# A change to a kernel

A Trainium2 kernel in Tile. Each change is traced through the code before it is run; then its result is given, and at the end why.

## The inputs

From the reference program:

~~~python
D_MODEL = 1024
BATCH = 1
SEQ = 256
DEPTH = 2
ATT_GROUPS = ((128, 1), (512, 4), (2048, 16))
ATT_HEADS_PER_GROUP = 4
ATT_HEAD_DIM = 64
ATT_HEADS = len(ATT_GROUPS) * ATT_HEADS_PER_GROUP
ATT_WIDTH = ATT_HEADS * ATT_HEAD_DIM
ATT_OUT_WIDTH = ATT_HEADS_PER_GROUP * ATT_HEAD_DIM
ROPE_THETA = 10000.0
SG_CHUNK = 128
SG_GROUPS = 6
SG_WIDTH = 768
SG_GROUP_DIM = SG_WIDTH // SG_GROUPS
ML_HEADS = 4
ML_HEAD_DIM = 192
ML_WIDTH = ML_HEADS * ML_HEAD_DIM
ML_CHUNK = 128
ML_CONV = 4
N_BRANCH = 3
IN_SIZES = (ATT_WIDTH, ATT_WIDTH, ATT_WIDTH, SG_WIDTH, SG_WIDTH, 2 * ML_WIDTH, ML_WIDTH, ML_WIDTH, ML_HEADS, ML_HEADS, N_BRANCH * D_MODEL)
N_IN = 9992
F_GATE_OFFSET = 6148
D_FF = 2816
N_EXPERTS = 8
TOP_K = 2
D_FF_EXPERT = 2816
N_DENSE = (DEPTH + 1) // 2
N_MOE = DEPTH // 2
LN_EPS = 1e-5
kernel_name = 'hybrid_dilated_gmlp_mlstm_moe_deepnorm'
~~~

The reference program's inputs, by name, type and shape:

~~~text
x: float32 [1, 256, 1024]
positions: int32 [1, 256]
w_in: float32 [2, 1024, 9992]
b_in: float32 [2, 9992]
conv_w: float32 [2, 4, 1536]
conv_b: float32 [2, 1536]
sg_ln_g: float32 [2, 768]
sg_ln_b: float32 [2, 768]
sg_w: float32 [2, 6, 128, 128]
sg_b: float32 [2, 6, 128]
w_br_a: float32 [2, 256, 1024]
w_br_b: float32 [2, 768, 1024]
w_br_c: float32 [2, 768, 1024]
w_out: float32 [2, 1024, 1024]
ln_g: float32 [2, 2, 1024]
ln_b: float32 [2, 2, 1024]
ffn_w1: float32 [1, 1024, 2816]
ffn_w3: float32 [1, 1024, 2816]
ffn_w2: float32 [1, 2816, 1024]
router_w: float32 [1, 1024, 8]
router_b: float32 [1, 8]
moe_w1: float32 [1, 8, 1024, 2816]
moe_w3: float32 [1, 8, 1024, 2816]
moe_w2: float32 [1, 8, 2816, 1024]
~~~

## The kernel

This version passes the check below. Parts that the changes do not touch are left out, as marked.

~~~python
import math
from contextlib import ExitStack
import numpy as np
import concourse.bass as bass
import concourse.tile as tile
from concourse import mybir
F32 = mybir.dt.float32
F32R = mybir.dt.float32r
BF16 = mybir.dt.bfloat16
I32 = mybir.dt.int32
U32 = mybir.dt.uint32
AF = mybir.ActivationFunctionType
OP = mybir.AluOpType
AX = mybir.AxisListType.X
PSUM = bass.MemoryType.PSUM
P = 128
NT = 2
D = 1024
KD = D // P
NIN = 9992
DFF = 2816
KF = DFF // P
NE = 8
ALPHA = 4.0 ** 0.25
EPS = 1e-5
NEG = -1e30
C_AQ, C_AK, C_AV, C_BU, C_BV = 0, 768, 1536, 2304, 3072
C_QK, C_CV, C_CO, C_IF, C_G = 3840, 5376, 6144, 6912, 6920
W_RAW, W_H, W_L = 7, 3, 3
N6, N3 = 9, 4
LEAD = 300
WCOLS, W0COLS = (1024, 1024, 768), (1024, 1024, 256)
HEAVY, H = 4, P // 2
URGENT = 4000
LINE = 128
def bcast(ap, n=P):
    return bass.AP(tensor=ap.tensor, offset=ap.offset, ap=[[0, n], [1, ap.shape[-1]]])
class Net:
    def __init__(self, tc, ctx, a):
        self.tc, self.nc, self.a = tc, tc.nc, a
        self.sb = ctx.enter_context(tc.tile_pool(name="sb", bufs=1))
        self.ps = ctx.enter_context(tc.tile_pool(name="ps", bufs=1, space=PSUM))
        self.ph = None
        self.uid = 0
    def _t(self, pool, tag, shape, dt, bufs):
        self.uid += 1
        name = f"{tag}_{self.uid}"
        n = int(np.prod(shape[1:]))
        q = LINE // (2 if dt == BF16 else 4)
        if n % q == 0 or pool is self.ps:
            return pool.tile(shape, dt, name=name, tag=tag, bufs=bufs)
        flat = pool.tile([shape[0], -(-n // q) * q], dt, name=name, tag=tag, bufs=bufs)[:, :n]
        if len(shape) == 2:
            return flat
        ax = [f"a{i}" for i in range(len(shape) - 1)]
        return flat.rearrange(f"p ({' '.join(ax)}) -> p {' '.join(ax)}", **dict(zip(ax[1:], shape[2:])))
    def t(self, tag, shape, dt=F32, bufs=1):
        return self._t(self.sb, tag, shape, dt, bufs)
    def p(self, tag, shape, dt=F32, bufs=1):
        return self._t(self.ph, tag, shape, dt, bufs)
    def m6(self, shape, dt=F32):
        return self.p("m6", shape, dt, N6)
    def m3(self, shape, dt=F32):
        return self.p("m3", shape, dt, N3)
    def e2(self, shape):
        return self.p("e2", shape, F32, 3)
    def sm(self, shape, dt=F32, bufs=6):
        return self.t(f"sm{int(np.prod(shape[1:]))}", shape, dt, bufs)
    def mm(self, shape):
        return self._t(self.ps, "mm", shape, F32, 4)
    def tr(self, shape):
        return self._t(self.ps, "tr", shape, F32, 4)
    def phase(self, name):
        net = self
        class Phase:
            def __enter__(s):
                s.cm = net.tc.tile_pool(name=name, bufs=1)
                net.ph = s.cm.__enter__()
            def __exit__(s, *e):
                net.ph = None
                return s.cm.__exit__(*e)
        return Phase()
    def weights(self, src, kk, n):
        nc = self.nc
        with self.tc.high_priority(LEAD):
            raw = self.t("raw", [P, kk, n], F32, W_RAW)
            nc.sync.dma_start(raw, src.rearrange("(k p) n -> p k n", p=P))
            h = self.t("wh", [P, kk, n], F32R, W_H)
            nc.scalar.copy(h, raw)
            lo = self.t("wl", [P, kk, n], F32R, W_L)
            nc.vector.tensor_tensor(lo, raw, h.bitcast(F32), OP.subtract)
        return h, lo
    def wchunk(self, w, c0, n):
        kk = 4 if n > 256 else 8
        out = []
        for k0 in range(0, KD, kk):
            h, lo = self.weights(w[k0 * P:(k0 + kk) * P, c0:c0 + n], kk, n)
            out += [(h[:, j, :], lo[:, j, :]) for j in range(kk)]
        return out
    def mac(self, ps, xh, xl, wh, wl, first, last):
        nc = self.nc
        nc.tensor.matmul(ps, xh, wh, start=first, stop=False)
        nc.tensor.matmul(ps, xl, wh, start=False, stop=False)
        nc.tensor.matmul(ps, xh, wl, start=False, stop=last)
    def gemm(self, ps, X, ws, k0=0, first=True, last=True):
        xh, xl = X
        n = len(ws)
        for j, (wh, wl) in enumerate(ws):
            self.mac(ps, xh[:, k0 + j, :], xl[:, k0 + j, :], wh, wl, first and j == 0, last and j == n - 1)
    def split(self, h, lo, src):
        self.nc.scalar.copy(h, src)
        self.nc.vector.tensor_tensor(lo, src, h.bitcast(F32), OP.subtract)
    def tsplit(self, src, n, h, lo):
        nc = self.nc
        for b0 in range(0, n, 4):
            nb = min(4, n - b0)
            pt = self.tr([P, nb, P])
            for b in range(nb):
                nc.tensor.transpose(pt[:, b, :], src[:, (b0 + b) * P:(b0 + b + 1) * P], self.ident)
            self.split(h[:, b0:b0 + nb, :], lo[:, b0:b0 + nb, :], pt)
    def const(self, name, shape, dt=F32):
        return self.t(name, shape, dt)
    def identity(self):
        nc = self.nc
        self.ones = self.const("ones", [P, P])
        nc.gpsimd.memset(self.ones, 1.0)
        self.ident = self.const("ident", [P, P])
        nc.gpsimd.affine_select(self.ident, self.ones, pattern=[[1, P]], compare_op=OP.is_equal, fill=0.0,
                                base=0, channel_multiplier=-1)
    def consts(self):
        nc, a, c = self.nc, self.a, self.const
        self.mhalf = c("mhalf", [P, 1])
        nc.gpsimd.memset(self.mhalf, -0.5)
        dist = self.m3([P, P], I32)
        nc.gpsimd.iota(dist, pattern=[[-1, P]], base=1024, channel_multiplier=1)
        self.mdiag = c("mdiag", [P, 3, P], BF16)
        self.moff = c("moff", [P, 3, P], BF16)
        md = self.m3([P, P], I32)
        mf = self.m3([P, P])
        nc.vector.memset(self.mdiag[:, 0, :], 0.0)
        nc.vector.memset(self.moff[:, 0, :], 0.0)
        for g, dil in ((1, 4), (2, 16)):
            nc.vector.tensor_scalar(md, dist, dil - 1, None, op0=OP.bitwise_and)
            nc.vector.tensor_copy(mf, md)
            nc.vector.tensor_scalar(self.moff[:, g, :], mf, 0.5, NEG, op0=OP.is_gt, op1=OP.mult)
            nc.vector.tensor_copy(self.mdiag[:, g, :], self.moff[:, g, :])
        for g in range(3):
            nc.gpsimd.affine_select(self.mdiag[:, g, :], self.mdiag[:, g, :], pattern=[[-1, P]],
                                    compare_op=OP.is_ge, fill=NEG, base=0, channel_multiplier=1)
        nc.gpsimd.affine_select(self.moff[:, 0, :], self.moff[:, 0, :], pattern=[[1, P]],
                                compare_op=OP.is_ge, fill=NEG, base=0, channel_multiplier=-1)
        self.mml = c("mml", [P, 2 * P], BF16)
        nc.vector.memset(self.mml, 0.0)
        nc.gpsimd.affine_select(self.mml[:, :P], self.mml[:, :P], pattern=[[1, P]], compare_op=OP.is_ge,
                                fill=-NEG, base=0, channel_multiplier=-1)
        fr = self.m3([P, 64])
        for i in range(32):
            f = float(np.float32(10000.0 ** (-i * (2.0 / 64))))
            nc.gpsimd.memset(fr[:, i:i + 1], f)
            nc.gpsimd.memset(fr[:, i + 32:i + 33], f)
        self.cos = c("cos", [P, NT, 32])
        self.sin = c("sin", [P, NT, 32])
# ... lines 163 to 169 left out
        for t in range(NT):
            pi = self.sm([P, 1], I32)
            nc.sync.dma_start(pi, bass.AP(tensor=pos.tensor, offset=pos.offset + t * P, ap=[[1, P], [1, 1]]))
            pf = self.sm([P, 1])
            nc.vector.tensor_copy(pf, pi)
            an = self.m3([P, 64])
            nc.vector.tensor_scalar(an, fr, pf, None, op0=OP.mult)
            k = self.m3([P, 64])
            nc.vector.tensor_scalar(k[:, :32], an[:, :32], 1 / tau, None, op0=OP.mult)
            nc.vector.tensor_scalar(k[:, 32:], an[:, 32:], 1 / tau, 0.25, op0=OP.mult, op1=OP.add)
            ki = self.m3([P, 64], I32)
            nc.vector.tensor_copy(ki, k)
            kf = self.m3([P, 64])
            nc.vector.tensor_copy(kf, ki)
            for cc in (c1, c2, c3):
                nx = self.m3([P, 64])
                nc.vector.scalar_tensor_tensor(nx, kf, -cc, an, op0=OP.mult, op1=OP.add)
                an = nx
            nc.vector.tensor_scalar(an[:, 32:], an[:, 32:], math.pi / 2, None, op0=OP.add)
            nc.vector.tensor_scalar(an, an, lim, -lim, op0=OP.min, op1=OP.max)
            nc.scalar.activation(self.sin[:, t, :], an[:, :32], AF.Sin)
            nc.scalar.activation(self.cos[:, t, :], an[:, 32:], AF.Sin)
            nc.vector.tensor_scalar(self.nsin[:, t, :], self.sin[:, t, :], -1.0, None, op0=OP.mult)
    def columns(self, l):
        nc, a = self.nc, self.a
        rows = self.m3([66, P])
        nc.sync.dma_start(rows[0:48, :], a["conv_w"][l].rearrange("j (c p) -> (j c) p", p=P))
        nc.sync.dma_start(rows[48:60, :], a["conv_b"][l].rearrange("(c p) -> c p", p=P))
        nc.sync.dma_start(rows[60:66, :], a["sg_b"][l])
        pt = self.tr([P, 66])
        nc.tensor.transpose(pt, rows, self.ident[:66, :66])
        cols = self.p("cols", [P, 66], F32, 1)
        nc.vector.tensor_copy(cols, pt)
        return cols
    def layer_norm(self, x, n, g, b):
        nc = self.nc
        step = n // 2
        st = self.sm([P, 2, 6])
        for i in range(2):
            nc.vector.bn_stats(st[:, i, :], x[:, i * step:(i + 1) * step])
        mv = self.sm([P, 2])
        nc.vector.bn_aggr(mv, st.rearrange("p a b -> p (a b)"))
        v = self.sm([P, 1])
        nc.gpsimd.tensor_scalar(v, mv[:, 1:2], EPS, None, op0=OP.add)
        r = self.sm([P, 1])
        nc.gpsimd.tensor_tensor(r, v, self.mhalf, OP.pow)
        nc.vector.scalar_tensor_tensor(x, x, mv[:, 0:1], g, op0=OP.subtract, op1=OP.mult)
        nc.vector.scalar_tensor_tensor(x, x, r, b, op0=OP.mult, op1=OP.add)
    def xsplit(self, x):
        h = self.t("xh", [P, KD, P], F32R, 2)
        lo = self.t("xl", [P, KD, P], F32R, 2)
        self.tsplit(x, KD, h, lo)
        return h, lo
    def add(self, gen):
        self.side.append(gen)
    def pump(self, n=1):
        while n and self.side:
            try:
                next(self.side[0])
                n -= 1
            except StopIteration:
                self.side.pop(0)
    def proj(self, w, bias, c0, n, X, evict):
        b = self.p("bias", [P, n], F32, 2)
        with self.tc.high_priority(LEAD):
            self.nc.sync.dma_start(b, bcast(bias[c0:c0 + n]))
        ws = self.wchunk(w, c0, n)
        for t in range(NT):
            ps = self.mm([P, n])
            self.gemm(ps, X[t], ws)
            evict(t, ps, b)
    def proj_add(self, w, bias, c0, n, X, dst):
        self.proj(w, bias, c0, n, X,
                  lambda t, ps, b: self.nc.vector.tensor_tensor(dst[:, t, :], ps, b, OP.add))
    def conv(self, src, dst, s, cols):
        nc = self.nc
        for c in range(6):
# ... lines 247 to 253 left out
            if c % 3 == 2:
                nc.scalar.activation(dst[:, c - 2:c + 1, :], dst[:, c - 2:c + 1, :], AF.Silu)
                yield
    def mlstm(self, qT, kT, v, og, gi, yT):
        nc = self.nc
        r4 = lambda: self.p("r4", [4, NT * P], F32, 5)
        pg = self.tr([4, 2, NT * P])
        for t in range(NT):
            for s in range(2):
                nc.tensor.transpose(pg[:, s, t * P:(t + 1) * P], gi[:, t, 4 * s:4 * s + 4], self.ident)
        e = r4()
        nc.scalar.activation(e, pg[:, 1, :], AF.Abs)
        nc.scalar.activation(e, e, AF.Exp, scale=-1.0)
        nc.scalar.activation(e, e, AF.Ln, bias=1.0)
        lf = r4()
        nc.vector.scalar_tensor_tensor(lf, pg[:, 1, :], 0.0, e, op0=OP.min, op1=OP.subtract)
        b = r4()
        nc.vector.tensor_tensor_scan(b, lf, lf, 0.0, OP.add, OP.bypass)
        A = r4()
        nc.vector.tensor_tensor(A, pg[:, 0, :], b, OP.subtract)
        G = r4()
        nc.vector.tensor_tensor_scan(G, A, A, 0.0, OP.max, OP.max)
        nm = r4()
        nc.vector.scalar_tensor_tensor(nm, b, -1.0, G, op0=OP.mult, op1=OP.subtract)
        pc = self.tr([P, NT, 2, 4])
        for t in range(NT):
            nc.tensor.transpose(pc[:, t, 0, :], A[:, t * P:(t + 1) * P], self.ident[:4, :4])
            nc.tensor.transpose(pc[:, t, 1, :], nm[:, t * P:(t + 1) * P], self.ident[:4, :4])
        col = self.p("col", [P, NT, 2, 4])
        nc.vector.tensor_copy(col[:, :, 0, :], pc[:, :, 0, :])
        nc.scalar.activation(col[:, :, 1, :], pc[:, :, 1, :], AF.Exp)
        yield
        sc = 192 ** -0.5
        yc = self.m6([P, NT, 768])
        def weigh(h):
            r0, blk = (0, 3 * h // 2) if h % 2 == 0 else (64, 3 * h // 2)
            pieces = [(0, P, blk), (0, 64, blk + 1)] if h % 2 == 0 else [(64, P, blk), (0, P, blk + 1)]
            pG = self.tr([P, NT * P])
            nc.tensor.matmul(pG, self.ident[:4, h:h + 1].to_broadcast([4, P]), G, start=True, stop=True)
            pS = self.tr([P, 3, P])
            for sb_, n0 in ((0, 0), (1, P)):
                o = pS[:, 0:2, :] if sb_ == 0 else pS[:, 2, :]
                for j, (p0, p1, bk) in enumerate(pieces):
                    nc.tensor.matmul(o, kT[p0:p1, bk, sb_ * P:(sb_ + 1) * P], qT[p0:p1, bk, n0:], start=j == 0,
                                     stop=j == 1)
            E = self.e2([P, 3, P])
            nc.vector.scalar_tensor_tensor(E[:, 0:2, :].rearrange("p a b -> p (a b)"), pG, col[:, 0, 0, h:h + 1],
                                           self.mml, op0=OP.subtract, op1=OP.max)
            nc.vector.scalar_tensor_tensor(E[:, 2, :], pG[:, P:], col[:, 1, 0, h:h + 1], self.mml[:, :P],
                                           op0=OP.subtract, op1=OP.max)
            nc.scalar.activation(E, E, AF.Exp, scale=-1.0)
            nc.vector.scalar_tensor_tensor(E, pS, sc, E, op0=OP.mult, op1=OP.mult)
            return E
        def read(h, E):
            for t in range(NT):
                pn = self.tr([P, 193])
                if t == 0:
                    nc.tensor.matmul(pn, E[:, 0, :], v[:, 0, h, :], start=True, stop=True)
                else:
                    nc.tensor.matmul(pn, E[:, 1, :], v[:, 0, h, :], start=True, stop=False)
                    nc.tensor.matmul(pn, E[:, 2, :], v[:, 1, h, :], start=False, stop=True)
                dn = self.sm([P, 1])
                nc.vector.tensor_tensor(dn, pn[:, 192:193], col[:, t, 1, h:h + 1], OP.max)
                nc.vector.scalar_tensor_tensor(dn, pn[:, 192:193], -1.0, dn, op0=OP.mult, op1=OP.max)
                rd = self.sm([P, 1])
                nc.vector.reciprocal(rd, dn)
                ys = yc[:, t, h * 192:(h + 1) * 192]
                nc.vector.scalar_tensor_tensor(ys, pn[:, 0:192], rd, og[:, t, h * 192:(h + 1) * 192],
                                               op0=OP.mult, op1=OP.mult)
        E = weigh(0)
        yield
        for h in range(4):
            En = weigh(h + 1) if h < 3 else None
            read(h, E)
            E = En
            yield
        for t in range(NT):
            o = self.m6([P, 2, 6, P], F32R)
            self.tsplit(yc[:, t, :], 6, o[:, 0], o[:, 1])
            yT.append((o[:, 0], o[:, 1]))
            yield
    def rope(self, tok, dst):
        nc = self.nc
        for i in range(2):
            for t in range(NT):
                v = tok[:, t, 384 * i:384 * i + 384].rearrange("p (h s d) -> p h s d", s=2, d=32)
                cs = self.cos[:, t, None, None, :].to_broadcast([P, 6, 2, 32])
                r = self.e2([P, 6, 2, 32])
                nc.vector.tensor_tensor(r, v, cs, OP.mult)
                u = self.e2([P, 6, 2, 32])
                ns = self.nsin[:, t, None, :].to_broadcast([P, 6, 32])
                sn = self.sin[:, t, None, :].to_broadcast([P, 6, 32])
                nc.vector.tensor_tensor(u[:, :, 0, :], v[:, :, 1, :], ns, OP.mult)
                nc.vector.tensor_tensor(u[:, :, 1, :], v[:, :, 0, :], sn, OP.mult)
                nc.vector.tensor_tensor(r, r, u, OP.add)
                pt = self.tr([P, 3, P])
                rf = r.rearrange("p h s d -> p (h s d)")
                for b in range(3):
                    nc.tensor.transpose(pt[:, b, :], rf[:, b * P:(b + 1) * P], self.ident)
                nc.scalar.copy(dst[:, 3 * i:3 * i + 3, t * P:(t + 1) * P], pt)
                yield
    def attention(self, qT, kT, v, yT):
        nc = self.nc
        ya = self.p("ya", [P, NT, 256])
        sc = 64 ** -0.5
        def score(h, t):
            nk = t + 1
            s = self.m3([P, nk, 3, P])
            for kb in range(nk):
                ps = self.tr([P, 3, P])
                for g in range(3):
                    hd = g * 4 + h
                    r0 = (hd % 2) * 64
                    nc.tensor.matmul(ps[:, g, :], qT[r0:r0 + 64, hd // 2, t * P:(t + 1) * P],
                                     kT[r0:r0 + 64, hd // 2, kb * P:(kb + 1) * P], start=True, stop=True)
                nc.vector.tensor_tensor(s[:, kb], ps, self.mdiag if kb == t else self.moff, OP.add)
            sf = s.rearrange("p k g c -> p (k g c)")
            mx = self.sm([P, 1])
            nc.vector.tensor_reduce(mx, sf, AX, OP.max)
            nb = self.sm([P, 1])
            nc.vector.tensor_scalar(nb, mx, -sc, None, op0=OP.mult)
            den = self.sm([P, 1])
            nc.scalar.activation(sf, sf, AF.Exp, bias=nb, scale=sc, accum_out=den)
            rd = self.sm([P, 1])
            nc.vector.reciprocal(rd, den)
            return s, rd
        def value(h, t, s, rd):
            nk = t + 1
            pT = self.m3([P, nk, 3, P])
            for kb in range(nk):
                pt = self.tr([P, 3, P])
                for g in range(3):
                    nc.tensor.transpose(pt[:, g, :], s[:, kb, g, :], self.ident)
                nc.scalar.copy(pT[:, kb], pt)
            po = self.tr([P, 64])
            n = 0
            for kb in range(nk):
                for g in range(3):
                    hd = g * 4 + h
                    nc.tensor.matmul(po, pT[:, kb, g, :], v[:, kb, hd * 64:hd * 64 + 64],
                                     start=n == 0, stop=n == 3 * nk - 1)
                    n += 1
            nc.vector.tensor_scalar(ya[:, t, h * 64:h * 64 + 64], po, rd, None, op0=OP.mult)
        units = [(h, t) for t in range(NT) for h in range(4)]
        cur = score(*units[0])
        yield
        o = None
        for i, u in enumerate(units):
            nxt = score(*units[i + 1]) if i + 1 < len(units) else None
            value(*u, *cur)
            cur = nxt
            if i % 4 == 3:
                t = i // 4
                o = o or self.m6([P, NT, 2, 2, P], F32R)
                self.tsplit(ya[:, t, :], 2, o[:, t, 0], o[:, t, 1])
                yT.append((o[:, t, 0], o[:, t, 1]))
            yield
    def spatial(self, l, u, v, cols, yT):
        nc, a = self.nc, self.a
        gb = self.m6([P, 2, 768])
        nc.sync.dma_start(gb[:, 0, :], bcast(a["sg_ln_g"][l]))
        nc.sync.dma_start(gb[:, 1, :], bcast(a["sg_ln_b"][l]))
        sw = self.m3([P, 6, P])
        nc.sync.dma_start(sw, a["sg_w"][l].rearrange("g t s -> t g s"))
        nc.gpsimd.affine_select(sw, sw, pattern=[[0, 6], [-1, P]], compare_op=OP.is_ge, fill=0.0, base=0,
                                channel_multiplier=1)
        wT = self.m3([P, 6, P])
        for i in range(2):
            pt = self.tr([P, 3, P])
            for j in range(3):
                nc.tensor.transpose(pt[:, j, :], sw[:, 3 * i + j, :], self.ident)
            nc.scalar.copy(wT[:, 3 * i:3 * i + 3, :], pt)
        yield
        for t in range(NT):
            self.layer_norm(v[:, t, :], 768, gb[:, 0, :], gb[:, 1, :])
            yield
            for i in range(2):
                pm = self.tr([P, 3, P])
                for j in range(3):
                    g = 3 * i + j
                    nc.tensor.matmul(pm[:, j, :], wT[:, g, :], v[:, t, g * P:(g + 1) * P], start=True, stop=True)
                for j in range(3):
                    g = 3 * i + j
                    us = u[:, t, g * P:(g + 1) * P]
                    nc.vector.scalar_tensor_tensor(us, pm[:, j, :], cols[:, 60 + g:61 + g], us, op0=OP.add,
                                                   op1=OP.mult)
            yield
            o = self.m6([P, 2, 6, P], F32R)
            self.tsplit(u[:, t, :], 6, o[:, 0], o[:, 1])
            yT.append((o[:, 0], o[:, 1]))
            yield
    def lnrow_ffn(self):
        return self.p("lnb", [P, D], F32, 2)
    def lnrow_moe(self):
        return self.t("xl", [P, D], F32, 2)
    def lnrows(self, l, i):
        new = self.lnrow_moe if l and i else self.lnrow_ffn if i else (lambda: self.m6([P, D]))
        gb, bb = new(), new()
        self.nc.sync.dma_start(gb, bcast(self.a["ln_g"][l, i]))
        self.nc.sync.dma_start(bb, bcast(self.a["ln_b"][l, i]))
        return gb, bb
    def mixer(self, l, x, X):
        nc, a = self.nc, self.a
        w, bias = a["w_in"][l], a["b_in"][l]
        self.side = []
        ya, yb, yc = [], [], []
        cols = self.columns(l)
        conv = []
        for s in range(2):
            src = self.m6([P, 6, 3 + NT * P])
            nc.gpsimd.memset(src[:, :, 0:3], 0.0)
            for i in range(2):
                def ev(t, ps, b):
                    tok = self.e2([P, 384])
                    nc.vector.tensor_tensor(tok, ps, b, OP.add)
                    pt = self.tr([P, 3, P])
                    for j in range(3):
                        nc.tensor.transpose(pt[:, j, :], tok[:, j * P:(j + 1) * P], self.ident)
                    nc.scalar.copy(src[:, 3 * i:3 * i + 3, 3 + t * P:3 + (t + 1) * P], pt)
                self.proj(w, bias, C_QK + 768 * s + 384 * i, 384, X, ev)
                self.pump()
            dst = self.m6([P, 6, NT * P])
            conv.append(dst)
            self.add(self.conv(src, dst, s, cols))
        v = self.m6([P, NT, 4, 193])
        nc.vector.memset(v[:, :, :, 192:193], 1.0)
        for i in range(2):
            self.proj(w, bias, C_CV + 384 * i, 384, X,
                      lambda t, ps, b: nc.vector.tensor_tensor(
                          v[:, t, 2 * i:2 * i + 2, 0:192], ps.rearrange("p (h d) -> p h d", h=2),
                          b.rearrange("p (h d) -> p h d", h=2), OP.add))
            self.pump()
        og = self.m6([P, NT, 768])
        gi = self.p("gi", [P, NT, 8])
        for i in range(2):
            def ev(t, ps, b):
                d = og[:, t, 384 * i:384 * i + 384]
                nc.vector.tensor_tensor(d, ps[:, :384], b[:, :384], OP.add)
                nc.scalar.activation(d, d, AF.Sigmoid)
                if i:
                    nc.vector.tensor_tensor(gi[:, t, :], ps[:, 384:], b[:, 384:], OP.add)
            self.proj(w, bias, C_CO + 384 * i, 384 + 8 * i, X, ev)
            self.pump()
        self.add(self.mlstm(conv[0], conv[1], v, og, gi, yc))
        qk = []
        for base in (C_AQ, C_AK):
            tok = self.m6([P, NT, 768])
            for i in range(2):
                self.proj_add(w, bias, base + 384 * i, 384, X, tok[:, :, 384 * i:384 * i + 384])
                self.pump(2)
            dst = self.m6([P, 6, NT * P])
            self.add(self.rope(tok, dst))
            qk.append(dst)
        av = self.m6([P, NT, 768])
        for i in range(2):
            self.proj_add(w, bias, C_AV + 384 * i, 384, X, av[:, :, 384 * i:384 * i + 384])
            self.pump(3)
        self.add(self.attention(*qk, av, ya))
        uv = []
        for base in (C_BU, C_BV):
            dst = self.m6([P, NT, 768])
            for i in range(2):
                def ev(t, ps, b):
                    d = dst[:, t, 384 * i:384 * i + 384]
                    nc.vector.tensor_tensor(d, ps, b, OP.add)
                    nc.scalar.activation(d, d, AF.Gelu_apprx_tanh)
                self.proj(w, bias, base + 384 * i, 384, X, ev)
                self.pump(3)
            uv.append(dst)
        self.add(self.spatial(l, *uv, cols, yb))
        gates = {}
        for n in range(2):
            for t in range(NT):
                gates[n, t] = self.m6([P, 3, 512])
            for br in range(3):
                def ev(t, ps, b):
                    d = gates[n, t][:, br, :]
                    nc.vector.tensor_tensor(d, ps, b, OP.add)
                    nc.scalar.activation(d, d, AF.Sigmoid)
                self.proj(w, bias, C_G + br * D + n * 512, 512, X, ev)
                self.pump(4)
        self.pump(1000)
        Z = [(self.t("xh", [P, KD, P], F32R, 2), self.t("xl", [P, KD, P], F32R, 2)) for t in range(NT)]
        for n in range(2):
            for br, (name, Y, nk) in enumerate((("w_br_a", ya, 2), ("w_br_c", yc, 6), ("w_br_b", yb, 6))):
                wb = a[name][l]
                gi_ = (0, 2, 1)[br]
                ws = []
                for k0 in range(0, nk, 3):
                    kk = min(3, nk - k0)
                    h, lo = self.weights(wb[k0 * P:(k0 + kk) * P, n * 512:(n + 1) * 512], kk, 512)
                    ws += [(h[:, j, :], lo[:, j, :]) for j in range(kk)]
# ... lines 546 to 552 left out
            for t in range(NT):
                h, lo = Z[t]
                self.tsplit(gates[n, t][:, 0, :], 4, h[:, 4 * n:4 * n + 4, :], lo[:, 4 * n:4 * n + 4, :])
        gb = self.lnrows(l, 0)
        Xn = []
        ws = [self.wchunk(a["w_out"][l], n * 512, 512) for n in range(2)]
        for t in range(NT):
# ... lines 560 to 563 left out
            with self.tc.high_priority(URGENT):
                self.layer_norm(x[t], D, *gb)
                Xn.append(self.xsplit(x[t]))
        return Xn
    def residual(self, x, n, ps):
        with self.tc.high_priority(URGENT):
            xs = x[:, n * 512:(n + 1) * 512]
            self.nc.vector.scalar_tensor_tensor(xs, xs, ALPHA, ps, op0=OP.mult, op1=OP.add)
    def close(self, x, acc, gb):
        nc = self.nc
        with self.tc.high_priority(URGENT):
            for n in range(2):
                xs = x[:, n * 512:(n + 1) * 512]
                nc.vector.scalar_tensor_tensor(xs, xs, ALPHA, acc[n], op0=OP.mult, op1=OP.add)
            self.layer_norm(x, D, *gb)
            return self.xsplit(x)
    def swiglu(self, Xs, w1, w3, part):
        nc = self.nc
        for c0 in range(0, DFF, 512):
            n = min(512, DFF - c0)
            j0, nb = c0 // P, n // P
            ws = [self.wchunk(w, c0, n) for w in (w1, w3)]
            ps = [[], []]
            for X in Xs:
                for i in range(2):
                    o = self.mm([P, n])
                    self.gemm(o, X, ws[i])
                    ps[i].append(o)
            for t in range(len(Xs)):
                s = self.p("hs", [P, n], F32, 2)
                nc.scalar.activation(s, ps[0][t], AF.Silu)
                nc.vector.tensor_tensor(s, s, ps[1][t], OP.mult)
                pt = self.tr([P, nb, P])
                for b in range(nb):
                    nc.tensor.transpose(pt[:, b, :], s[:, b * P:(b + 1) * P], self.ident)
                h, lo = part[t]
                self.split(h[:, j0:j0 + nb, :], lo[:, j0:j0 + nb, :], pt)
    def ffn(self, l, x, X):
        nc, a = self.nc, self.a
        G = [[self.p(f"g{t}{i}", [P, KF, P], F32R) for i in range(2)] for t in range(NT)]
# ... lines 604 to 607 left out
        def step(t, k, h, lo, ns=(0, 1)):
            for n in ns:
                c = slice(n * 512, (n + 1) * 512)
                self.mac(acc[t][n], G[t][0][:, k, :], G[t][1][:, k, :], h[:, c], lo[:, c], k == 0, k == KF - 1)
        held = []
# ... lines 613 to 622 left out
        for t in range(NT):
            for n in range(2):
                for it in held:
                    step(t, *it, ns=(n,))
            Xn.append(self.close(x[t], acc[t], gb))
        return Xn
    def route(self, x, X):
        nc, a = self.nc, self.a
        self.tri = self.p("tri", [P, P])
        nc.gpsimd.affine_select(self.tri, self.ones, pattern=[[1, P]], compare_op=OP.is_gt, fill=0.0,
                                base=0, channel_multiplier=-1)
        self.iota = self.p("iota", [P, P])
        nc.gpsimd.iota(self.iota, pattern=[[1, P]], base=0, channel_multiplier=0,
                       allow_small_or_imprecise_dtypes=True)
        self.iota2 = self.p("iota2", [P, P])
        nc.gpsimd.iota(self.iota2, pattern=[[0, 2], [1, H]], base=0, channel_multiplier=0,
                       allow_small_or_imprecise_dtypes=True)
        rw = self.p("rw", [P, KD, NE])
        rb = self.p("rb", [P, NE])
        rhl = self.p("rhl", [P, KD, 2, NE], F32R)
        with self.tc.high_priority(LEAD):
            nc.sync.dma_start(rw, a["router_w"][0].rearrange("(k p) e -> p k e", p=P))
            nc.sync.dma_start(rb, bcast(a["router_b"][0]))
            self.split(rhl[:, :, 0, :], rhl[:, :, 1, :], rw)
        sel = self.p("sel", [P, NT, NE])
        self.gate = self.p("gate", [P, NT, NE])
        self.slot = slot = self.p("slot", [P, NT, NE])
        i8 = self.iota[:, :NE]
        for t in range(NT):
            ps = self.tr([P, 2, NE])
            for k in range(KD):
                r = rhl[:, k].rearrange("p a e -> p (a e)")
                nc.tensor.matmul(ps, X[t][0][:, k, :], r, start=k == 0, stop=False)
                nc.tensor.matmul(ps, X[t][1][:, k, :], r, start=False, stop=k == KD - 1)
            lg = self.sm([P, NE])
            nc.vector.tensor_tensor(lg, ps[:, 0, :], rb, OP.add)
            nc.vector.tensor_tensor(lg, lg, ps[:, 1, :], OP.add)
            mx = self.sm([P, NE])
            nc.vector.max(mx, lg)
            ix = self.sm([P, NE], U32)
            nc.vector.max_index(ix, mx, lg)
            fx = self.sm([P, NE])
            nc.vector.tensor_copy(fx, ix)
            o0 = self.p("o0", [P, NE], F32, 2)
# ... lines 667 to 669 left out
            nc.vector.tensor_tensor(sel[:, t, :], o0, o1, OP.add)
            ps = self.tr([P, NE])
            if t:
                nc.tensor.matmul(ps, self.ones, sel[:, 0, :], start=True, stop=False)
            nc.tensor.matmul(ps, self.tri, sel[:, t, :], start=not t, stop=True)
            nc.vector.scalar_tensor_tensor(slot[:, t, :], ps, 1.0, sel[:, t, :], op0=OP.add, op1=OP.mult)
            nc.vector.tensor_scalar(slot[:, t, :], slot[:, t, :], -1.0, None, op0=OP.add)
            d = self.sm([P, 1])
            nc.vector.tensor_tensor(d, mx[:, 1:2], mx[:, 0:1], OP.subtract)
            e = self.sm([P, 1])
            nc.scalar.activation(e, d, AF.Exp)
            s = self.sm([P, 1])
            nc.vector.tensor_scalar(s, e, 1.0, None, op0=OP.add)
            w0 = self.sm([P, 1])
            nc.vector.reciprocal(w0, s)
            w1 = self.sm([P, 1])
            nc.vector.tensor_tensor(w1, e, w0, OP.mult)
            nc.vector.tensor_scalar(o0, o0, w0, None, op0=OP.mult)
            nc.vector.scalar_tensor_tensor(self.gate[:, t, :], o1, w1, o0, op0=OP.mult, op1=OP.add)
        ps = self.tr([P, NE])
        for t in range(NT):
            nc.tensor.matmul(ps, self.ones, sel[:, t, :], start=not t, stop=t == NT - 1)
        self.rank(ps, i8)
    def rank(self, counts, i8):
        nc = self.nc
        sq = [P, NE, NE]
        key = self.p("key", [P, NE])
        nc.vector.scalar_tensor_tensor(key, counts, float(NE), i8, op0=OP.mult, op1=OP.subtract)
        nc.vector.tensor_scalar(key[:, 0:1], key[:, 0:1], 1e5, None, op0=OP.add)
        over = self.p("over", sq)
        nc.vector.tensor_tensor(over, key[:, None, :].to_broadcast(sq), key[:, :, None].to_broadcast(sq), OP.is_gt)
        rk = self.p("rk", [P, NE])
        nc.vector.tensor_reduce(rk, over, AX, OP.add)
        pick = self.p("pick", sq)
        nc.vector.tensor_tensor(pick, rk[:, None, :].to_broadcast(sq), i8[:, :, None].to_broadcast(sq), OP.is_equal)
# ... lines 705 to 729 left out
    def onehots(self, es, slot, iotas, dt, tag, bufs):
        nc = self.nc
        n = len(es)
        po = self.p(tag + "p", [P, NT, n, P], dt, bufs)
        for t in range(NT):
            for i, e in enumerate(es):
                nc.vector.tensor_scalar(po[:, t, i, :], iotas[i], slot[:, t, e:e + 1], None, op0=OP.is_equal)
        return po
    def slots(self, es, gate, po, dt, tag, bufs):
        nc = self.nc
        n = len(es)
        pT = self.p(tag + "t", [P, n, NT, P], dt, bufs)
# ... lines 742 to 752 left out
        return pT, gs
    def gather(self, xt, po):
        nc = self.nc
        heavy = [self.t("xh", [P, KD, P], F32R, 2), self.t("xl", [P, KD, P], F32R, 2)]
        light = self.t("xh", [P, KD, P], F32R, 2)
        for b0 in range(0, KD, 2):
# ... lines 759 to 768 left out
    def pair(self, xt, p):
        es = (p, HEAVY + p)
        po = self.onehots(es, self.rslot, (self.iota, self.iota2), F32R, "o", 1)
        return es, po, self.gather(xt, po)
    def address(self, ws, r):
        e = self.nc.values_load(self.order[0:1, r:r + 1], engines=[mybir.EngineType.SP], min_val=0, max_val=NE - 1)
        return [w[bass.ds(e, 1)].rearrange("e k n -> (e k) n") for w in ws]
    def moe(self, l, x, X, out):
# ... lines 777 to 787 left out
        G = [self.p(f"g{i}", [P, KF, P], F32R) for i in range(2)]
# ... lines 789 to 800 left out
        pT, gs = self.slots(es, self.rgate, po, F32R, "o", 2)
        for p in range(HEAVY):
# ... lines 803 to 805 left out
            if p:
                G = [self.p(f"g{i}", [P, KF, P], F32R) for i in range(2)]
# ... lines 808 to 831 left out
    def down(self, w, G, g, tags, last):
# ... lines 833 to 835 left out
        def step(n, k, h, lo):
            c = slice(n * 512, (n + 1) * 512)
            if len(G) == 1:
                nc.tensor.matmul(acc[n], G[0][:, k, :], h[:, c], start=k == 0, stop=False)
                nc.tensor.matmul(acc[n], G[0][:, k, :], lo[:, c], start=False, stop=k == KF - 1)
            else:
                self.mac(acc[n], G[0][:, k, :], G[1][:, k, :], h[:, c], lo[:, c], k == 0, k == KF - 1)
# ... lines 843 to 862 left out
        return y
    def combine(self, x, pT, ys):
        nc = self.nc
        for t in range(NT):
            for n in range(2):
                c = slice(n * 512, (n + 1) * 512)
                ps = self.mm([P, 512])
                for q, y in enumerate(ys):
                    nc.tensor.matmul(ps, pT[:, q // 2, t, :], y[:, c], start=q == 0, stop=q == len(ys) - 1)
                nc.vector.tensor_tensor(x[t][:, c], x[t][:, c], ps, OP.add)
# ... lines 873 to 875 left out
        ps = [[], []]
# ... lines 877 to 890 left out
        nu, nb, kk = n // m, m // P, 8 if n < 512 else 2
# ... lines 892 to 915 left out
        nb, kk = m // P, 2
# ... lines 917 to 936 left out
        pt = self.tr([P, nb, P])
# ... lines 938 to 995 left out
def body(tc, out, **a):
    nc = tc.nc
    with ExitStack() as ctx:
        net = Net(tc, ctx, a)
        x = []
        with net.phase("mix0"):
            with tc.high_priority(URGENT):
# ... lines 1003 to 1006 left out
                X = [net.xsplit(x[t]) for t in range(NT)]
            net.consts()
            X = net.mixer(0, x, X)
        with net.phase("ffn"):
            X = net.ffn(0, x, X)
        with net.phase("mix1"):
            X = net.mixer(1, x, X)
        with net.phase("moe"):
            net.moe(1, x, X, out[0])
_INS = ['x', 'positions', 'w_in', 'b_in', 'conv_w', 'conv_b', 'sg_ln_g', 'sg_ln_b', 'sg_w', 'sg_b',
        'w_br_a', 'w_br_b', 'w_br_c', 'w_out', 'ln_g', 'ln_b', 'ffn_w1', 'ffn_w3', 'ffn_w2',
        'router_w', 'router_b', 'moe_w1', 'moe_w3', 'moe_w2']
def kernel(**inputs):
# ... lines 1020 to 1023 left out
    for name in _INS:
        v = np.ascontiguousarray(inputs[name])
        arrays[f"in_{name}_dram"] = v
        args[name] = nc.dram_tensor(f"in_{name}_dram", v.shape, mybir.dt.from_np(v.dtype), kind="ExternalInput").ap()
    out = nc.dram_tensor("out_0_dram", (1, NT * P, D), F32, kind="ExternalOutput").ap()
# ... lines 1029 to 1033 left out
~~~

## The check

Each version is built for the chip and then run in the instruction-level simulator with its race detector on. The run must end, and the outputs must be finite and agree with the reference within bounds. A version can fail by a data race, a semaphore race, a deadlock, NaN or inf, wrong values, a read of memory that it has not written, or a refusal by the build. The simulator fills memory that was never written with NaN and refuses most reads of bytes that still belong to an earlier tile. Tile gives a tile its slot at its first write; tiles of one tag take their slots in the order in which the code first writes them, while other ready work may be reordered; a deadlock over slots is found when the kernel is built.

## Change 1, to the kernel above

~~~diff
--- before.py
+++ after.py
@@ -209,9 +209,9 @@
             nc.vector.bn_stats(st[:, i, :], x[:, i * step:(i + 1) * step])
         mv = self.sm([P, 2])
         nc.vector.bn_aggr(mv, st.rearrange("p a b -> p (a b)"))
+        r = self.sm([P, 1])
         v = self.sm([P, 1])
-        nc.gpsimd.tensor_scalar(v, mv[:, 1:2], EPS, None, op0=OP.add)
-        r = self.sm([P, 1])
+        nc.vector.tensor_scalar(v, mv[:, 1:2], EPS, None, op0=OP.add)
         nc.gpsimd.tensor_tensor(r, v, self.mhalf, OP.pow)
         nc.vector.scalar_tensor_tensor(x, x, mv[:, 0:1], g, op0=OP.subtract, op1=OP.mult)
         nc.vector.scalar_tensor_tensor(x, x, r, b, op0=OP.mult, op1=OP.add)
@@ -285,25 +285,32 @@
         yield
         sc = 192 ** -0.5
         yc = self.m6([P, NT, 768])
-        def weigh(h):
-            r0, blk = (0, 3 * h // 2) if h % 2 == 0 else (64, 3 * h // 2)
-            pieces = [(0, P, blk), (0, 64, blk + 1)] if h % 2 == 0 else [(64, P, blk), (0, P, blk + 1)]
-            pG = self.tr([P, NT * P])
-            nc.tensor.matmul(pG, self.ident[:4, h:h + 1].to_broadcast([4, P]), G, start=True, stop=True)
-            pS = self.tr([P, 3, P])
+        def weigh(h0):
+            pG, pS, Es = [], [], []
+            for h in (h0, h0 + 1):
+                pg = self.tr([P, NT * P])
+                nc.tensor.matmul(pg, self.ident[:4, h:h + 1].to_broadcast([4, P]), G, start=True, stop=True)
+                pG.append(pg)
+            b0 = 3 * h0 // 2
+            pieces = [[(0, P, b0), (0, H, b0 + 1)], [(0, P, b0 + 2), (H, P, b0 + 1)]]
+            pS = [self.tr([P, 3, P]) for i in range(2)]
             for sb_, n0 in ((0, 0), (1, P)):
-                o = pS[:, 0:2, :] if sb_ == 0 else pS[:, 2, :]
-                for j, (p0, p1, bk) in enumerate(pieces):
-                    nc.tensor.matmul(o, kT[p0:p1, bk, sb_ * P:(sb_ + 1) * P], qT[p0:p1, bk, n0:], start=j == 0,
-                                     stop=j == 1)
-            E = self.e2([P, 3, P])
-            nc.vector.scalar_tensor_tensor(E[:, 0:2, :].rearrange("p a b -> p (a b)"), pG, col[:, 0, 0, h:h + 1],
-                                           self.mml, op0=OP.subtract, op1=OP.max)
-            nc.vector.scalar_tensor_tensor(E[:, 2, :], pG[:, P:], col[:, 1, 0, h:h + 1], self.mml[:, :P],
-                                           op0=OP.subtract, op1=OP.max)
-            nc.scalar.activation(E, E, AF.Exp, scale=-1.0)
-            nc.vector.scalar_tensor_tensor(E, pS, sc, E, op0=OP.mult, op1=OP.mult)
-            return E
+                for j in range(2):
+                    for i in range(2):
+                        p0, p1, bk = pieces[i][j]
+                        o = pS[i][:, 0:2, :] if sb_ == 0 else pS[i][:, 2, :]
+                        nc.tensor.matmul(o, kT[p0:p1, bk, sb_ * P:(sb_ + 1) * P], qT[p0:p1, bk, n0:], start=j == 0,
+                                         stop=j == 1)
+            for i, h in enumerate((h0, h0 + 1)):
+                E = self.e2([P, 3, P])
+                nc.vector.scalar_tensor_tensor(E[:, 0:2, :].rearrange("p a b -> p (a b)"), pG[i],
+                                               col[:, 0, 0, h:h + 1], self.mml, op0=OP.subtract, op1=OP.max)
+                nc.vector.scalar_tensor_tensor(E[:, 2, :], pG[i][:, P:], col[:, 1, 0, h:h + 1], self.mml[:, :P],
+                                               op0=OP.subtract, op1=OP.max)
+                nc.scalar.activation(E, E, AF.Exp, scale=-1.0)
+                nc.vector.scalar_tensor_tensor(E, pS[i], sc, E, op0=OP.mult, op1=OP.mult)
+                Es.append(E)
+            return Es
         def read(h, E):
             for t in range(NT):
                 pn = self.tr([P, 193])
@@ -320,13 +327,12 @@
                 ys = yc[:, t, h * 192:(h + 1) * 192]
                 nc.vector.scalar_tensor_tensor(ys, pn[:, 0:192], rd, og[:, t, h * 192:(h + 1) * 192],
                                                op0=OP.mult, op1=OP.mult)
-        E = weigh(0)
-        yield
-        for h in range(4):
-            En = weigh(h + 1) if h < 3 else None
-            read(h, E)
-            E = En
+        for h0 in (0, 2):
+            Es = weigh(h0)
             yield
+            for i in range(2):
+                read(h0 + i, Es[i])
+                yield
         for t in range(NT):
             o = self.m6([P, 2, 6, P], F32R)
             self.tsplit(yc[:, t, :], 6, o[:, 0], o[:, 1])
@@ -354,60 +360,59 @@
                 yield
     def attention(self, qT, kT, v, yT):
         nc = self.nc
-        ya = self.p("ya", [P, NT, 256])
         sc = 64 ** -0.5
-        def score(h, t):
+        def score(hp, t):
             nk = t + 1
-            s = self.m3([P, nk, 3, P])
+            s = [self.m3([P, nk, 3, P]) for i in range(2)]
             for kb in range(nk):
-                ps = self.tr([P, 3, P])
+                ps = [self.tr([P, 3, P]) for i in range(2)]
                 for g in range(3):
-                    hd = g * 4 + h
-                    r0 = (hd % 2) * 64
-                    nc.tensor.matmul(ps[:, g, :], qT[r0:r0 + 64, hd // 2, t * P:(t + 1) * P],
-                                     kT[r0:r0 + 64, hd // 2, kb * P:(kb + 1) * P], start=True, stop=True)
-                nc.vector.tensor_tensor(s[:, kb], ps, self.mdiag if kb == t else self.moff, OP.add)
-            sf = s.rearrange("p k g c -> p (k g c)")
-            mx = self.sm([P, 1])
-            nc.vector.tensor_reduce(mx, sf, AX, OP.max)
-            nb = self.sm([P, 1])
-            nc.vector.tensor_scalar(nb, mx, -sc, None, op0=OP.mult)
-            den = self.sm([P, 1])
-            nc.scalar.activation(sf, sf, AF.Exp, bias=nb, scale=sc, accum_out=den)
-            rd = self.sm([P, 1])
-            nc.vector.reciprocal(rd, den)
-            return s, rd
-        def value(h, t, s, rd):
+                    bk = g * 2 + hp
+                    for i in range(2):
+                        r = slice(i * H, i * H + H)
+                        nc.tensor.matmul(ps[i][:, g, :], qT[r, bk, t * P:(t + 1) * P], kT[r, bk, kb * P:(kb + 1) * P],
+                                         start=True, stop=True)
+                for i in range(2):
+                    nc.vector.tensor_tensor(s[i][:, kb], ps[i], self.mdiag if kb == t else self.moff, OP.add)
+            for i in range(2):
+                sf = s[i].rearrange("p k g c -> p (k g c)")
+                mx = self.sm([P, 1])
+                nc.vector.tensor_reduce(mx, sf, AX, OP.max)
+                nb = self.sm([P, 1])
+                nc.vector.tensor_scalar(nb, mx, -sc, None, op0=OP.mult)
+                den = self.sm([P, 1])
+                nc.scalar.activation(sf, sf, AF.Exp, bias=nb, scale=sc, accum_out=den)
+                rd = self.sm([P, 1])
+                nc.vector.reciprocal(rd, den)
+                nc.vector.tensor_scalar(sf, sf, rd, None, op0=OP.mult)
+            return s
+        def value(hp, t, s, o):
             nk = t + 1
-            pT = self.m3([P, nk, 3, P])
-            for kb in range(nk):
-                pt = self.tr([P, 3, P])
-                for g in range(3):
-                    nc.tensor.transpose(pt[:, g, :], s[:, kb, g, :], self.ident)
-                nc.scalar.copy(pT[:, kb], pt)
-            po = self.tr([P, 64])
+            pT = [self.m3([P, nk, 3, P]) for i in range(2)]
+            for i in range(2):
+                for kb in range(nk):
+                    pt = self.tr([P, 3, P])
+                    for g in range(3):
+                        nc.tensor.transpose(pt[:, g, :], s[i][:, kb, g, :], self.ident)
+                    nc.scalar.copy(pT[i][:, kb], pt)
+            po = self.tr([P, P])
             n = 0
             for kb in range(nk):
                 for g in range(3):
-                    hd = g * 4 + h
-                    nc.tensor.matmul(po, pT[:, kb, g, :], v[:, kb, hd * 64:hd * 64 + 64],
-                                     start=n == 0, stop=n == 3 * nk - 1)
+                    for i in range(2):
+                        c = (g * 4 + 2 * hp + i) * H
+                        nc.tensor.matmul(po[i * H:i * H + H, :], v[:, kb, c:c + H], pT[i][:, kb, g, :],
+                                         start=n == 0, stop=n == 3 * nk - 1)
                     n += 1
-            nc.vector.tensor_scalar(ya[:, t, h * 64:h * 64 + 64], po, rd, None, op0=OP.mult)
-        units = [(h, t) for t in range(NT) for h in range(4)]
-        cur = score(*units[0])
-        yield
-        o = None
-        for i, u in enumerate(units):
-            nxt = score(*units[i + 1]) if i + 1 < len(units) else None
-            value(*u, *cur)
-            cur = nxt
-            if i % 4 == 3:
-                t = i // 4
-                o = o or self.m6([P, NT, 2, 2, P], F32R)
-                self.tsplit(ya[:, t, :], 2, o[:, t, 0], o[:, t, 1])
-                yT.append((o[:, t, 0], o[:, t, 1]))
-            yield
+            self.split(o[:, 0, hp, :], o[:, 1, hp, :], po)
+        o = self.m6([P, NT, 2, 2, P], F32R)
+        for t in range(NT):
+            for hp in range(2):
+                s = score(hp, t)
+                yield
+                value(hp, t, s, o[:, t])
+                yield
+            yT.append((o[:, t, 0], o[:, t, 1]))
     def spatial(self, l, u, v, cols, yT):
         nc, a = self.nc, self.a
         gb = self.m6([P, 2, 768])
~~~

### Trace

1. Hunks in order.
 - `layer_norm`: `r` is named before `v`, and the EPS add moves from `nc.gpsimd` to `nc.vector` (tag sm1, 6 slots).
 - `weigh`: takes heads `h0, h0+1` together, with four `tr` tiles (PSUM, 4 slots) and two `e2` tiles (3 slots); the matmuls are interleaved.
 - `mlstm` driver: pairs of heads, and a different number of yields.
 - `attention.score`: two heads per call, `m3` (4 slots) two at a time, two `tr` per `kb`, normalisation moved onto `sf`.
 - `attention.value`: output is transposed into `po[i*H:i*H+H, :]`, then `split` straight into `o`; `ya` is gone, and `o` (tag m6, 9 slots) is written earlier.

2. `layer_norm`. Does naming `r` first swap the slots? A slot is given at first write. `v` is written by `nc.vector.tensor_scalar(v, mv[:, 1:2], EPS, ...)`, then `r` by the pow, so slot order is still v, r. The pow on GpSimd reads `v` across engines, and Tile generates that semaphore. `mv` and `v` are SBUF fp32, legal for VectorE.

3. `weigh`, indices. For h0=0: b0=0, pieces `[(0,P,0),(0,64,1)]` and `[(0,P,2),(64,P,1)]`. Head 0 covers features 0..191, that is block 0 and the lower half of block 1. Head 1 covers 192..383, the upper half of block 1 and block 2. For h0=2: b0=3, blocks 3, 4 lower, 5, 4 upper; features 384..767. This matches the old blocks; only the addition order for odd heads is reversed.

4. `weigh`, PSUM bits. Trip sb_=0: pS0 full rows start, pS1 full rows start, pS0 rows 0-63 stop, pS1 rows 64-127 stop. Then sb_=1 starts on column block 2 of the same banks. A start clears the written bits of the bank in the written quadrants, not the data. Could that lose a partial sum? Block 0:2 has had its j=1 matmul by then, so nothing is added to it later. The two open groups lie in two tiles, hence two banks.

5. Row tiles in one bank. The Trainium skill's PSUM page says two writes from different row tiles must not meet in one bank. Rows 0-63 go only to pS0 and rows 64-127 only to pS1. Each bank's other writes use all 128 rows, which overlap in the array with either half. In `score`, `ps[0]` takes only rows 0-63 and `ps[1]` only rows 64-127, so no bank sees both halves.

6. `tr` slots. pG0, pG1, pS0 and pS1 are all live: exactly 4 of 4. Is a fifth needed before one is released? The following instructions are DVE and ACT operations on `E`, which need only `e2`. pG0 is released after its two subtract operations, pS0 after the last multiply. Earlier `tr` tiles are released by instructions earlier in the code. No yield falls inside `weigh`, so no other code claims a `tr` in between.

7. `e2` slots. Es hold two of three across yields. `rope` needs r and u together, which would be four. Can it run meanwhile? `pump` always takes `self.side[0]`, and rope is queued behind `mlstm`, so every E has been read by then. The `ev` that uses `e2` in the QK projection is traced before `self.add(self.mlstm(...))`. For `weigh(2)`, E2 takes the third slot and E3 the slot freed by `read(0)`, earlier in the code.

8. Yields. New `mlstm`: 1 + 2·(1+2) + 2 = 9 (old 8). `attention`: 2·2·2 = 8 (old 9). Pumps: tokq runs mlstm 1-4; tokk runs 5-8; av runs 9, rope q 1-4, rope k 1; u runs rope k 2-4, then attention 1-3; the spatial-v projection runs attention 4-8 and its end. Spatial starts where it did before.

9. `m6` slots, counted on that timeline.
 - tokk written: conv0, conv1, v, og, yc, tokq, tokk = 7.
 - After `read(3)` the conv outputs, v and og are dead. mlstm's two outputs, av, tokq, tokk and rope q's dst make 6.
 - First write of u: tokk, two mlstm outputs, av, qT, kT, u = 7. tokk then dies.
 - Attention's second step writes `o` early: 7. The spatial v follows: 8 of 9.
 - Attention ends: av, qT and kT die, leaving 5. Two gates, gb and the first spatial output bring it to 9; gb dies before the second spatial output.
 The earlier first write of `o` fits.

10. `m3` slots. s0, s1, pT0, pT1 make 4 of 4. The next `score` takes s0's slot, freed by transposes earlier in the code. Spatial's sw and wT come after attention; conv's hidden lines finish before it.

11. `score` arithmetic. hd = 4g+2hp+i, so hd//2 = 2g+hp = `bk`, and hd%2 = i selects rows 64i. `den` covers all blocks, and `rd` multiplies `sf` per query partition before any transpose. sm1: four tiles per head, consumed in sequence, none carried over a yield. `tr`: two per kb, released by the mask add.

12. `value`. lhsT is `v[:, kb, c:c+H]` [128 keys, 64], rhs is `pT[i]` [128 keys, 128 queries]; the output is [64, 128] at partition 0 or 64. Column c = 64·hd is right. The output's start partition selects column tile 0 or 64, both allowed positions. Two groups are open at once in one bank: does i=1's start at n=0 wipe i=0's bits? The same PSUM page gives clearing per bank and 32-partition quadrant: i=0 clears quadrants 0-1, i=1 quadrants 2-3. Three trips for t=0 and six for t=1 then accumulate correctly. Different column tiles may write one bank, in disjoint partitions.

13. `self.split(o[:, 0, hp, :], o[:, 1, hp, :], po)`. Partition i·64+d of block hp is feature (2hp+i)·64+d, the old `ya` column after transposition. All of `po` is written before ACT reads it. `o[:, t]` is [P,2,2,P]; hp=0 and 1 fill both blocks. The t=1 append runs after the eighth yield, on the third step of `pump(3)`, and `pump(1000)` stands before any use of `ya`.

14. Weighing. No fault is found. The riskiest new access is the pair of interleaved accumulation groups in `po`, closed by `po[i * H:i * H + H, :]` keeping them in separate quadrants. Second is `tr` at four of four, closed by `weigh` having no yield and no fifth tile. The forecast is a pass; the remaining doubt is the builder's treatment of fp32 column tiles.

Verdict before the run: it passes the check (chance of passing: 85 in 100).

### Result

The version passed the check. It also gave the right result on a Trainium2 chip.

## Why change 1 passed

A near version was refused by the build:

~~~text
AssertionError: tensor_scalar on nc.gpsimd: op0=add and op1=pow must each be one of bypass, add, subtract, mult, max, min, is_equal, is_gt, is_ge, is_le, is_lt, the Pool engine's TENSOR_SCALAR op set (neuron-cc: NCC_IXCG966 "Instruction engine check failed (Pool)"; a bit-vector op pair is a Vector-engine-only form there, NCC_IBIR766). not_equal and the bit-vector ops run on nc.vector.tensor_scalar; divide, pow, mod and abs_max on neither engine's tensor_scalar
  line 535, in mixer: self.pump(4)
  line 224, in pump: next(self.side[0])
  line 429, in spatial: self.layer_norm(v[:, t, :], 768, gb[:, 0, :], gb[:, 1, :])
[cut]
~~~

From that version to this one:

~~~diff
--- before.py
+++ after.py
@@ -130,4 +130,6 @@
     def consts(self):
         nc, a, c = self.nc, self.a, self.const
+        self.mhalf = c("mhalf", [P, 1])
+        nc.gpsimd.memset(self.mhalf, -0.5)
         dist = self.m3([P, P], I32)
         nc.gpsimd.iota(dist, pattern=[[-1, P]], base=1024, channel_multiplier=1)
@@ -209,5 +211,7 @@
         nc.vector.bn_aggr(mv, st.rearrange("p a b -> p (a b)"))
         r = self.sm([P, 1])
-        nc.gpsimd.tensor_scalar(r, mv[:, 1:2], EPS, -0.5, op0=OP.add, op1=OP.pow)
+        v = self.sm([P, 1])
+        nc.vector.tensor_scalar(v, mv[:, 1:2], EPS, None, op0=OP.add)
+        nc.gpsimd.tensor_tensor(r, v, self.mhalf, OP.pow)
         nc.vector.scalar_tensor_tensor(x, x, mv[:, 0:1], g, op0=OP.subtract, op1=OP.mult)
         nc.vector.scalar_tensor_tensor(x, x, r, b, op0=OP.mult, op1=OP.add)
~~~

The line most easily broken is the variance power in `layer_norm`. This version splits it: `nc.vector.tensor_scalar(v, mv[:, 1:2], EPS, None, op0=OP.add)`, then `nc.gpsimd.tensor_tensor(r, v, self.mhalf, OP.pow)`. The near version fused both as `nc.gpsimd.tensor_scalar(r, mv[:, 1:2], EPS, -0.5, op0=OP.add, op1=OP.pow)`. Its message gives the deciding rule: pow is outside the Pool engine's TENSOR_SCALAR op set, and on neither engine's `tensor_scalar`. The rule is per instruction form: the two-tensor pow built and ran on the chip.

The two-tensor form needs -0.5 as a tensor. `nc.gpsimd.memset(self.mhalf, -0.5)` in `consts` writes it, and `body` calls `net.consts()` before `net.mixer(0, x, X)`. The near version's traceback enters `layer_norm` from `spatial`, inside `mixer`. The kernel before the change already had the legal pair; there the add stood on GpSimd, and add is in the message's list.

The other bold edit, two groups open in `po`, holds because `po[i * H:i * H + H, :]` gives each group its own two quadrants; the PSUM page has `first_mm` clear bits per bank and quadrant.

The trace in hindsight. The forecast was right. Step 12 decided the boldest edit. Step 2 calls the add "legal for VectorE" but never tests pow on GpSimd, which is where the near version failed.

One claim is too wide. Step 5: "no bank sees both halves" holds for one tile, not for a bank. A t=0 unit writes five `tr` tiles (two `ps`, two `pt`, one `po`) over four slots, so a bank can hold `ps[0]` once and `ps[1]` later; the slot's release after the mask add keeps them apart.

The counts 9 and 8 yields, 9 `m6`, 4 `m3` and 4 `tr` recount correctly. Step 10 rests on the left-out lines of `conv`. The chip result settles the doubt over fp32 column tiles.

To carry over. When a scalar chain is moved or fused on GpSimd, check each op against the op set of that exact instruction form: pow is refused in `tensor_scalar`, yet runs in `tensor_tensor` with a written constant tile.
